# A change to a kernel

A Trainium2 kernel in Tile. Each change is traced through the code before it is run; then its result is given, and at the end why.

## The inputs

From the reference program:

~~~python
D_MODEL = 1024
BATCH = 1
SEQ = 256
DEPTH = 2
GRID_W = 64
CTX_LEN = 256
N_EVEN = (DEPTH + 1) // 2
N_ODD = DEPTH // 2
EPS = 1e-6
GLA_HEADS = 4
GLA_DK = D_MODEL // 16
GLA_DV = D_MODEL // 8
GLA_RANK = 16
GLA_TAU = 16.0
GLA_CHUNK = 64
ML_HEADS = 4
ML_D = D_MODEL // 8
ML_CONV = 3
ML_CHUNK = 64
D_INNER = 2 * D_MODEL
SSD_HEADDIM = 64
SSD_HEADS = D_INNER // SSD_HEADDIM
SSD_GROUPS = 4
SSD_HPG = SSD_HEADS // SSD_GROUPS
SSD_STATE = 128
SSD_CONV = 3
SSD_CHUNK = 128
D_FF = 2816
FFN_CONV = 3
GLA_QK = GLA_HEADS * GLA_DK
GLA_V = GLA_HEADS * GLA_DV
ML_W = ML_HEADS * ML_D
EVEN_SIZES = (GLA_QK, GLA_QK, GLA_V, GLA_V, ML_W, ML_W, ML_W, ML_W, 4 * ML_HEADS)
EVEN_IN = sum(EVEN_SIZES)
SSD_BC = SSD_GROUPS * SSD_STATE
SSD_CONV_CH = D_INNER + 2 * SSD_BC
ODD_SIZES = (D_INNER, SSD_CONV_CH, 2 * SSD_HEADS)
ODD_IN = sum(ODD_SIZES)
kernel_name = 'hybrid_gla_mlstm_ssd_prefix_dit'
~~~

## The kernel

This version passes the check below. Parts that the changes do not touch are left out, as marked.

~~~python
from contextlib import ExitStack
import numpy as np
import concourse.bass as bass
import concourse.tile as tile
from concourse import mybir
from concourse._compat import with_exitstack
F32 = mybir.dt.float32
F32R = mybir.dt.float32r
I32 = mybir.dt.int32
AF = mybir.ActivationFunctionType
ALU = mybir.AluOpType
AX = mybir.AxisListType
P = 128
D = 1024
KD = 8
TL = 256
T = 512
SEGS = ((0, 0, 256), (1, 256, 512))
EPS = 1e-6
PARTS = ((0, 0, 0, 256, 0, 0), (0, 1, 128, 256, 0, 256), (1, 0, 0, 128, 384, 0), (1, 1, 0, 256, 256, 128))
NEG = -1e30
ONACT = ((0, 0), (1, 1))
FF = 22
_off = {}
_n = 0
for _name, _w in (
    ("modb", 96), ("nmg", 16), ("nfg", 16), ("fng", 8), ("mcw", 24), ("mcb", 8), ("gab", 4),
# ... lines 28 to 32 left out
NPRM = _n
NFC = 44 * 10
class Ctx:
    pass
DBG = None
@with_exitstack
def block_kernel(ctx: ExitStack, tc: tile.TileContext, A: dict, out: bass.AP):
    nc = tc.nc
    PSUM = bass.MemoryType.PSUM
    v, s, g, te = nc.vector, nc.scalar, nc.gpsimd, nc.tensor
    def dump(name, ap):
        if DBG is not None and name in DBG:
            DBG[name](nc, name, ap)
    cp = ctx.enter_context(tc.tile_pool(name="cp", bufs=1))
    xp = ctx.enter_context(tc.tile_pool(name="xp", bufs=1))
    hp = ctx.enter_context(tc.tile_pool(name="hp", bufs=1))
    rawp = ctx.enter_context(tc.tile_pool(name="rawp", bufs=2))
    wp = ctx.enter_context(tc.tile_pool(name="wp", bufs=4))
    np_ = ctx.enter_context(tc.tile_pool(name="np_", bufs=2))
    psg = ctx.enter_context(tc.tile_pool(name="psg", bufs=4, space=PSUM))
    psm = ctx.enter_context(tc.tile_pool(name="psm", bufs=3, space=PSUM))
    psv = ctx.enter_context(tc.tile_pool(name="psv", bufs=1, space=PSUM))
    drp = ctx.enter_context(tc.tile_pool(name="drp", bufs=2, space=bass.MemoryType.DRAM))
    _u = [0]
    def nm(b):
        _u[0] += 1
        return f"{b}_{_u[0]}"
    def t2(shape=(P, T), dt=F32):
        return np_.tile(list(shape), dt, tag="t2", name=nm("t2"), bufs=6)
    def gps():
        return psg.tile([P, 512], F32, tag="g", name=nm("gps"))
    def vps():
        return psv.tile([P, 512], F32, tag="v", name=nm("vps"))
    def mps():
        return psm.tile([P, 512], F32, tag="m", name=nm("mps"))
    def load(src, shape, dt=F32, eng=None):
        n = nm("c")
        t = cp.tile(shape, dt, tag=n, name=n)
        (eng or nc.scalar).dma_start(out=t, in_=src)
        return t
    cv = load(A["cv"], [P, 16])
    prm = load(A["prm"], [P, NPRM])
    xT = [xp.tile([P, T], F32, tag=f"x{k}", name=f"x{k}") for k in range(KD)]
    def pc(name, i=0, n=1):
        o = _off[name] + i
        return prm[:, o:o + n]
    ones = cp.tile([P, 256], F32, tag="ones", name="ones")
    g.memset(ones, 1.0)
    def rsqrt(ss, scale, eps):
        n = ss.shape[-1]
        m, y, w = (np_.tile([P, 16], F32, tag=t, name=nm(t), bufs=2)[:, :n] for t in ("rm", "ry", "rw"))
        v.tensor_scalar(out=m, in0=ss, scalar1=scale, scalar2=eps, op0=ALU.mult, op1=ALU.add)
        v.tensor_scalar(out=w.bitcast(I32), in0=m.bitcast(I32), scalar1=1, scalar2=None, op0=ALU.logical_shift_right)
        v.tensor_scalar(out=y.bitcast(I32), in0=w.bitcast(I32), scalar1=-1.0, scalar2=1597463007.0, op0=ALU.mult, op1=ALU.add)
        for _ in range(3):
            v.tensor_tensor(out=w, in0=y, in1=y, op=ALU.mult)
            v.scalar_tensor_tensor(out=w, in0=w, scalar=-0.5, in1=m, op0=ALU.mult, op1=ALU.mult)
            v.scalar_tensor_tensor(out=y, in0=w, scalar=1.5, in1=y, op0=ALU.add, op1=ALU.mult)
        return y
    def colsum(sq, c=0, ps=None):
        nt = sq.shape[-1] // P
        ps = vps() if ps is None else ps
        for t in range(nt):
            te.matmul(out=ps[:, c + t:c + t + P], lhsT=sq[:, t * P:(t + 1) * P], rhs=ones[:, :P], start=True, stop=True)
        return ps[:, c:c + nt]
    def spread(col, out):
        nt = col.shape[-1]
        ps = vps()[:, :nt * P]
        for t in range(nt):
            te.transpose(ps[:, t * P:(t + 1) * P], col[:, t:t + 1].to_broadcast([P, P]), ident)
        s.copy(out=out, in_=ps)
    class Stream:
        def __init__(self, src, nblocks, fill=None, every=1, skip=0, ahead=1, pool=rawp, eng=lambda u: v):
            self.src, self.n, self.ahead = src, nblocks, ahead
            self.fill, self.every, self.skip, self.pool, self.eng = fill, every, skip, pool, eng
            self.raw = self.rawi = None
            self.units = {}
        def load(self, d):
            if self.rawi != d:
                w = min(16, self.n - d * 16) * P
                self.raw = self.pool.tile([P, 2048], F32, tag="raw", name=nm("raw"))
                nc.sync.dma_start(out=self.raw[:, :w if d else 1024], in_=self.src[d, :, :w if d else 1024])
                self.rawi = d
                if self.fill and d >= self.skip and (d - self.skip) % self.every == 0:
                    self.fill.pop(0)()
        def split(self, u):
            self.load(u // 2)
            if u == 1:
                nc.sync.dma_start(out=self.raw[:, 1024:], in_=self.src[0, :, 1024:])
            n = min(8, self.n - u * 8) * P
            o = (u % 2) * 1024
            hi = wp.tile([P, 1024], F32R, tag="wh", name=nm("wh"))
            lo = wp.tile([P, 1024], F32R, tag="wl", name=nm("wl"))
            rw = self.raw[:, o:o + n]
            s.activation(out=hi[:, :n], in_=rw, func=AF.Copy)
            self.eng(u).tensor_tensor(out=lo[:, :n], in0=rw, in1=hi[:, :n].bitcast(F32), op=ALU.subtract)
            self.units[u] = (hi, lo)
        def get(self, b):
            u = b // 8
            for x in range(u, min(u + 1 + self.ahead, (self.n + 7) // 8)):
                if x not in self.units:
                    self.split(x)
            return (*self.units[u], (b % 8) * P)
    def mm3(ps, lhi, llo, rhi, rlo, first, last):
        te.matmul(out=ps, lhsT=lhi, rhs=rhi, start=first, stop=False)
        te.matmul(out=ps, lhsT=llo, rhs=rhi, start=False, stop=False)
        te.matmul(out=ps, lhsT=lhi, rhs=rlo, start=False, stop=last)
    def gemm_f(st, b0, nk, acts, c0=0, c1=T, bank=gps, ks=None):
        ps = bank()[:, :c1 - c0]
        for k in range(nk) if ks is None else ks:
            hi, lo, c = st.get(b0 + k)
            ah, al = acts(k)
            mm3(ps, hi[:, c:c + P], lo[:, c:c + P], ah[:, c0:c1], al[:, c0:c1], k == 0, k == nk - 1)
        return ps
    def gemm_k(st, b0, nk, acts, spans, pss=None, ks=None):
        n = len(spans)
        pss = [gps()[:, :c1 - c0] for c0, c1 in spans] if pss is None else pss
        for k in range(nk) if ks is None else ks:
            for i, span in enumerate(spans):
                if span is None:
                    continue
                c0, c1 = span
                hi, lo, c = st.get(b0 + n * k + i)
                ah, al = acts(k)
                mm3(pss[i], hi[:, c:c + P], lo[:, c:c + P], ah[:, c0:c1], al[:, c0:c1], k == 0, k == nk - 1)
        return pss
    def gemm_t(st, b0, nk, acts, tiles):
        pss = [gps() for _ in tiles]
        for k in range(nk):
            hi, lo, c = st.get(b0 + 4 * k)
            ah, al = acts(k)
            for ps, t in zip(pss, tiles):
                sl = slice(t * P, (t + 1) * P)
                te.matmul(out=ps, lhsT=ah[:, sl], rhs=hi[:, c:c + 512], start=k == 0, stop=False)
                te.matmul(out=ps, lhsT=ah[:, sl], rhs=lo[:, c:c + 512], start=False, stop=False)
                te.matmul(out=ps, lhsT=al[:, sl], rhs=hi[:, c:c + 512], start=False, stop=k == nk - 1)
        return pss
    spad = cp.tile([P, KD, 32], F32, tag="spad", name="spad")
    g.memset(spad, 0.0)
    cth = cp.tile([P, 16], F32, tag="cth", name="cth")
# ... lines 173 to 175 left out
    ident = load(A["ident"], [P, P])
    comps = [[cp.tile([P, KD, 2], F32, tag=f"mod{l}_{i}", name=f"mod{l}_{i}") for i in range(6)] for l in range(2)]
    def mod_chunk(l, j, pool=rawp, psa=vps, tag="raw", n=2, bufs=None):
        ps = psa()
        w = KD // n
        for i in range(n):
            raw = pool.tile([P, w * 512], F32, tag=tag, name=nm("rawm"), bufs=bufs)
            nc.sync.dma_start(out=raw, in_=A["modw"][l, j, :, i * w * 512:(i + 1) * w * 512])
            for kk in range(w):
                k = i * w + kk
                te.matmul(out=ps[32 * (k % 4):32 * (k % 4) + 32, :], lhsT=spad[:, k, :], rhs=raw[:, kk * 512:(kk + 1) * 512],
                          start=k < 4, stop=k >= 4)
        mod_out(l, 4 * j, 4, ps, psa)
    def mod_part(q, pool, psa):
        ps = psa()[:, :256]
        raw = pool.tile([P, 2048], F32, tag="raw", name=nm("rawm"))
        nc.sync.dma_start(out=raw, in_=A["mods"][q])
        for k in range(KD):
            te.matmul(out=ps[32 * (k % 4):32 * (k % 4) + 32, :], lhsT=spad[:, k, :], rhs=raw[:, k * 256:(k + 1) * 256],
                      start=k < 4, stop=k >= 4)
        mod_out(0, 2 * q, 2, ps, psa)
    def mod_out(l, c, n, ps, psa):
        ev = t2((P, n * P))
        s.copy(out=ev, in_=ps)
        pt = psa()[:, :n * P].rearrange("p (a b) -> p a b", b=P)
# ... lines 201 to 206 left out
        v.tensor_tensor(out=dst, in0=dst, in1=col("modb", l * 48 + c), op=ALU.add)
        if i in (1, 4):
            v.scalar_tensor_tensor(out=dst, in0=dst, scalar=1.0, in1=col("nmg" if i == 1 else "nfg", l * 8 + k), op0=ALU.add, op1=ALU.mult)
    accs = np_.tile([P, T], F32, tag="acc", name="acc", bufs=1)
    class Norm:
        def __init__(self, c0, c1):
            self.c = slice(c0, c1)
            self.n = c1 - c0
            self.acc = accs[:, self.c]
        def add(self, k):
            sq = t2((P, self.n)) if k else self.acc
            s.activation(out=sq, in_=xT[k][:, self.c], func=AF.Square)
            if 0 < k < KD - 1:
                v.tensor_tensor(out=self.acc, in0=self.acc, in1=sq, op=ALU.add)
            if k == KD - 1:
                ps = vps()
                self.most = np_.tile([P, 4], F32, tag="most", name=nm("most"))[:, :self.n // P]
                v.tensor_copy(out=self.most, in_=colsum(self.acc, 0, ps))
                v.tensor_tensor(out=self.most, in0=colsum(sq, 256, ps), in1=self.most, op=ALU.add)
        def cols(self):
            return rsqrt(self.most, 1.0 / D, EPS)
        def row(self):
            r = np_.tile([P, T], F32, tag="rstd", name=nm("rstd"), bufs=1)[:, :self.n]
            spread(self.cols(), r)
            return r
    def norm_mod(l, comp_sh, comp_sc, segs, r, between=lambda k, acts: None, tiles=None):
        c0, c1 = segs[0][1], segs[-1][2]
        hs = [] if tiles is None else tiles
        sh, sc = comps[l][comp_sh], comps[l][comp_sc]
        acts = lambda k: hs[k]
        for k in range(KD):
            between(k, acts)
            y = t2()
            for ci, a, b in segs:
                v.scalar_tensor_tensor(out=y[:, a:b], in0=xT[k][:, a:b], scalar=sc[:, k, ci:ci + 1], in1=r[:, a - c0:b - c0],
                                       op0=ALU.mult, op1=ALU.mult)
            if tiles is None:
                hs.append(htiles(k))
            h_, l_ = hs[k]
            for ci, a, b in segs:
                s.activation(out=h_[:, a:b], in_=y[:, a:b], func=AF.Identity, bias=sh[:, k, ci:ci + 1])
            for ci, a, b in segs:
                v.scalar_tensor_tensor(out=l_[:, a:b], in0=y[:, a:b], scalar=sh[:, k, ci:ci + 1], in1=h_[:, a:b].bitcast(F32),
                                       op0=ALU.add, op1=ALU.subtract)
        return acts
    def htiles(k):
        return (hp.tile([P, T], F32R, tag=f"hh{k}", name=nm("hh")), hp.tile([P, T], F32R, tag=f"hl{k}", name=nm("hl")))
    def residual(l, comp, m, ps, segs, base=0):
        gt = comps[l][comp]
        for ci, a, b in segs:
            v.scalar_tensor_tensor(out=xT[m][:, a:b], in0=ps[:, a - base:b - base], scalar=gt[:, m, ci:ci + 1], in1=xT[m][:, a:b],
                                   op0=ALU.mult, op1=ALU.add)
    def conv_side(y, ps, w0, w2):
        n = ps.shape[-1] // 256
        yv, pv = y.rearrange("p (g t) -> p g t", t=256), ps.rearrange("p (g t) -> p g t", t=256)
        v.scalar_tensor_tensor(out=yv[:, :, 1:256], in0=pv[:, :, 0:255], scalar=w0, in1=yv[:, :, 1:256], op0=ALU.mult, op1=ALU.add)
        v.scalar_tensor_tensor(out=yv[:, :, 0:255], in0=pv[:, :, 1:256], scalar=w2, in1=yv[:, :, 0:255], op0=ALU.mult, op1=ALU.add)
    E = Ctx()
# ... lines 265 to 269 left out
    def warm(n, rhs):
        for _ in range(n):
            te.matmul(out=wps[:, :256], lhsT=ones[:, :P], rhs=rhs, start=True, stop=True)
    with tc.tile_pool(name="stp", bufs=6) as stp:
        warm(10, ones)
        nrm = Norm(0, T)
# ... lines 276 to 278 left out
        parts = lambda i: (mod_part(4 + i, stp, mps), mod_part(i, stp, mps))
# ... lines 280 to 285 left out
        def start(k, acts):
            if k in (2, 4, 6):
                parts(k // 2)
            if 0 < k < 7:
                gemm_k(W0, 0, KD, acts, [(0, T)] * 4, pss0, (k - 1,))
        acts = norm_mod(0, 0, 1, SEGS, r, start)
    fill0 = [lambda j=j: mod_chunk(0, j) for j in (4, 5, 8, 9, 6, 7)]
    fill1 = [lambda j=j: mod_chunk(1, j) for j in (3, 0, 1, 4, 5, 8, 9, 6, 7, 11)]
    E.fill0, E.W0 = fill0, W0
    nrm = Norm(0, T)
# ... lines 296 to 300 left out
    mod_chunk(1, 2, rawp, mps)
    acts = norm_mod(0, 3, 4, SEGS, r)
    with ExitStack() as st:
        hs, nrms = [], [Norm(a, b) for _, a, b in SEGS]
        def then(m, sgs):
            for sg in sgs:
                nrms[sg[0]].add(m)
                if m == KD - 1:
                    hs[:] = hs or [htiles(k) for k in range(KD)]
                    norm_mod(1, 0, 1, (sg,), nrms[sg[0]].row(), tiles=hs)
        conv_ffn(E, st, 0, acts, fill1[:-1], then)
    for k in range(KD):
        dump(f"x2_{k}", xT[k])
    with ExitStack() as st:
        nrm = Norm(256, T)
        odd_mixer(E, st, lambda k: hs[k], nrm.add)
    for k in range(KD):
        dump(f"x3_{k}", xT[k])
    with ExitStack() as st:
        r = nrm.row()
        mod_chunk(1, 10, rawp, mps)
        acts = norm_mod(1, 3, 4, SEGS[1:], r)
        op = st.enter_context(tc.tile_pool(name="outp", bufs=1))
        ot = op.tile([P, 2, D], F32, tag="ot", name="ot")
        def turn(k):
            y = op.tile([P, TL], F32, tag="yt", name=nm("yt"), bufs=2)
            s.activation(out=y, in_=xT[k][:, 256:T], func=AF.Copy, scale=pc("fng", k))
            pt = mps()
            for t in range(2):
                te.transpose(pt[:, t * P:(t + 1) * P], y[:, t * P:(t + 1) * P], ident)
            s.copy(out=ot[:, :, k * P:(k + 1) * P], in_=pt[:, :TL].rearrange("p (t n) -> p t n", n=P))
        nrm = Norm(256, T)
        def then(m, sgs):
            nrm.add(m)
            if 0 < m < KD - 1:
                turn(m - 1)
        conv_ffn(E, st, 1, acts, fill1[-1:], then)
        r = nrm.cols()
        turn(KD - 2)
        turn(KD - 1)
        for h in range(2):
            for t in range(2):
                y = ot[:, t, h * 512:(h + 1) * 512]
                if h == 0:
                    v.tensor_scalar(out=y, in0=y, scalar1=r[:, t:t + 1], scalar2=None, op0=ALU.mult)
                else:
                    s.activation(out=y, in_=y, func=AF.Copy, scale=r[:, t:t + 1])
                nc.sync.dma_start(out=out[t, :, h * 512:(h + 1) * 512], in_=y)
def even_mixer(E, st, acts, pss0, then):
    nc, tc, A = E.nc, E.tc, E.A
    v, s, g, te = E.v, E.s, E.g, E.te
    pc, nm, mps, dump, ident, ones = E.pc, E.nm, E.mps, E.dump, E.ident, E.ones
    W = E.W0
    W.fill, W.every, W.skip = E.fill0, 1, 2
    ep = st.enter_context(tc.tile_pool(name="ep", bufs=1))
    sp = st.enter_context(tc.tile_pool(name="sp", bufs=2))
    def T_(shape, tag, dt=F32, bufs=None, pool=None):
        return (pool or ep).tile(shape, dt, tag=tag, name=nm(tag), bufs=bufs or (2 if pool is sp else 1))
    def cl(n, shape, dt=F32):
        t = ep.tile(shape, dt, tag="c_" + n, name="c_" + n)
        nc.sync.dma_start(out=t, in_=A[n])
        return t
# ... lines 363 to 375 left out
    s.copy(out=qk[0][:, 1, :], in_=pss0[3])
    s.copy(out=qk[1][:, 1, :], in_=E.gemm_f(W, 32, KD, acts))
    LF = T_([64, T], "mk1")
# ... lines 379 to 382 left out
    LA = []
# ... lines 384 to 394 left out
    for _, m_ in logs:
        last = s.activation(out=m_, in_=m_, func=AF.Exp, scale=-1.0)
    with tc.issue_after(last.ins):
        for _, m_ in logs:
# ... lines 399 to 401 left out
    CF, CR = [], []
# ... lines 403 to 410 left out
    LI = Gs[0:64, :]
    M_ = T_([64, T], "mk2")
    B_ = T_([64, T], "mk3")
# ... lines 414 to 421 left out
    for _, a, e in SEGS:
        sc_(out=B_[fr, a:e], data0=ones[fr, :], data1=LF[fr, a:e], initial=0.0, op0=ALU.mult, op1=ALU.add)
        sc_(out=rv(B_, a, e), data0=ones[br, :], data1=rv(LF, a, e), initial=0.0, op0=ALU.mult, op1=ALU.add)
    PR = T_([64, T], "mq0")
    AW = T_([64, T], "mq1")
    v.tensor_tensor(out=PR, in0=B_, in1=M_, op=ALU.subtract)
    RQ = T_([P, T], "mq2")
# ... lines 429 to 435 left out
    prd = E.drp.tile([8, 768], F32, tag="prd", name="prd", bufs=1)
# ... lines 437 to 440 left out
    for t, ps in enumerate(E.gemm_t(W, 40, KD, acts, range(4))):
        s.copy(out=gv[:, t, :], in_=ps)
    sgg = [T_([P, T], f"sgg{h}") for h in range(4)]
    for h in range(4):
        ps = E.gemm_f(W, 72 + 8 * h, KD, acts)
# ... lines 446 to 450 left out
    RQT = T_([P, 4, P], "RQT")
    pt = mps().rearrange("p (a b) -> p a b", b=P)
    for a in range(4):
        te.transpose(pt[:, a, :], RQ[:, a * P:(a + 1) * P], ident)
    s.copy(out=RQT, in_=pt)
    wsT = T_([P, 2, 2, 32], "wsT")
    pt = mps()[:, :P].rearrange("p (a b) -> p a b", b=64)
    for a in range(2):
        te.transpose(pt[:, a, :], wz[:, a * P:(a + 1) * P], ident[:64, :64])
    s.copy(out=wsT.rearrange("p a d h -> p a (d h)"), in_=pt)
    def conv_silu(b0, ti, out):
        ps = E.gemm_f(W, b0, KD, acts)
        w = lambda i: pc("mcw", 3 * ti + i)
        y = E.t2()
        s.activation(out=y, in_=ps, func=AF.Identity, scale=w(1), bias=pc("mcb", ti))
        E.conv_side(y, ps, w(0), w(2))
        th = E.t2()
        s.activation(out=th, in_=y, func=AF.Tanh, scale=0.5)
        v.scalar_tensor_tensor(out=out, in0=th, scalar=1.0, in1=y, op0=ALU.add, op1=ALU.mult)
# ... lines 470 to 475 left out
    for j in range(2):
# ... lines 477 to 480 left out
        def scores(Q, K, sink, flip=0):
            pps = [mps().rearrange("p (a b) -> p a b", b=P) for _ in range(2)]
            for t in range(4):
                for par in range(2):
                    r = slice(64 * par, 64 * par + 64)
                    sl, so = slice(t * P, (t + 1) * P), slice((t ^ flip) * P, ((t ^ flip) + 1) * P)
                    te.matmul(out=pps[par][:, t, :], lhsT=K[r, so], rhs=Q[r, sl], start=True, stop=True)
            for par in range(2):
                sink(par, pps[par])
        def masked(n):
            m = lev[:, n * P:(n + 1) * P].unsqueeze(1).to_broadcast([P, 4, P])
            return lambda par, pp: v.copy_predicated(out=att[par], mask=m, data=pp)
        idb = ident.unsqueeze(1).to_broadcast([P, 4, P])
        scores(q, k, lambda par, pp: v.scalar_tensor_tensor(out=att[par], in0=pp, scalar=2.0, in1=idb, op0=ALU.mult, op1=ALU.mult))
        for n in range(8):
# ... lines 496 to 498 left out
            EX = T_([P, 2, T], "b4", pool=sp, bufs=4)
# ... lines 500 to 516 left out
            Q, K = EX[:, 0, :], EX[:, 1, :]
# ... lines 518 to 524 left out
        KE = E.t2((P, 2, 256))
# ... lines 526 to 528 left out
        QI = E.t2((P, 2, 256))
# ... lines 530 to 534 left out
        pt = mps().rearrange("p (a b) -> p a b", b=P)
# ... lines 536 to 538 left out
        KT = E.t2((P, 4, P))
        s.copy(out=KT, in_=pt)
# ... lines 541 to 544 left out
        S = E.t2((P, 2, 256))
        v.tensor_tensor(out=S, in0=pst, in1=hblk.unsqueeze(1).to_broadcast([P, 2, 256]), op=ALU.mult)
        og = T_([P, 2, 2, 2, P], "b4", pool=sp, bufs=4)
        for sg in range(2):
# ... lines 549 to 573 left out
    QS = 0.25 * P ** -0.5
    hmp = [T_([P, 2, T], "qk", bufs=2) for _ in range(2)]
    hm = [hmp[h // 2][:, h % 2, :].rearrange("p (t n) -> p t n", n=P) for h in range(4)]
    def head(h):
        PB = T_([P, 2, T], "b4", pool=sp, bufs=4)
# ... lines 579 to 582 left out
        pt = mps()[:, :256].rearrange("p (a b) -> p a b", b=P)
# ... lines 584 to 594 left out
        C = E.t2((P, 2, 129))
        s.copy(out=C.rearrange("p d n -> p (d n)"), in_=pc_)
        v.tensor_tensor(out=qa, in0=qa, in1=mq[h][:, 256:512].unsqueeze(1).to_broadcast([P, 2, 256]), op=ALU.mult)
        for sg in range(2):
# ... lines 599 to 602 left out
            X = T_([P, 2, 384], "b4", pool=sp, bufs=4)
# ... lines 604 to 633 left out
        sq = E.t2((P, 4, P))
        s.activation(out=sq, in_=hm[h], func=AF.Square)
        ss = T_([P, 4], "ssm", pool=sp)
        v.tensor_reduce(out=ss, in_=sq, axis=AX.X, op=ALU.add)
        ss = E.rsqrt(ss, 1.0 / P, 4 * EPS)
        v.tensor_tensor(out=hm[h], in0=hm[h], in1=ss.unsqueeze(2).to_broadcast([P, 4, P]), op=ALU.mult)
        h_, l_ = E.htiles(4 + h)
        pt = mps()
# ... lines 642 to 647 left out
    hh, hl = [], []
    def gates():
        for t, ps in enumerate(E.gemm_t(W, 200, KD, acts, range(4))):
            s.activation(out=mo[:, t, :], in_=ps, func=AF.Tanh, scale=0.5)
        for h in range(4):
            h_, l_ = E.htiles(h)
            s.activation(out=h_, in_=sgg[h], func=AF.Copy)
            v.tensor_tensor(out=l_, in0=sgg[h], in1=h_.bitcast(F32), op=ALU.subtract)
            hh.append(h_)
            hl.append(l_)
# ... lines 658 to 671 left out
    WO = E.Stream(A["wout0"], 64)
    oa = lambda k: (hh[k], hl[k])
    for m, ps in enumerate(E.gemm_k(WO, 0, KD, oa, [(0, T)] * 4)):
        E.residual(0, 2, m, ps, SEGS)
        then(m)
    for m in range(4, KD):
        E.residual(0, 2, m, E.gemm_f(WO, 8 * m, KD, oa), SEGS)
        then(m)
def conv_ffn(E, st, l, acts, fill, then):
    nc, tc, A = E.nc, E.tc, E.A
    v, s, g = E.v, E.s, E.g
    nm = E.nm
    full = l == 0
    n = T if full else TL
    c0 = T - n
    lo = n - TL
    segs = SEGS if full else SEGS[1:]
    fp = st.enter_context(tc.tile_pool(name="fp", bufs=1))
    fs = st.enter_context(tc.tile_pool(name="fs", bufs=6))
    ur = st.enter_context(tc.tile_pool(name="ur", bufs=2))
    fcw = fp.tile([P, NFC], F32, tag="fcw", name=nm("fcw"))
    nc.scalar.dma_start(out=fcw, in_=A["fcw"][l])
    up = E.Stream(A[f"up{l}"], 44 * KD, fill, 1, 2 if full else 7, pool=ur, eng=lambda u: g)
    def centre(ps, ti):
        y = fs.tile([P, n], F32, tag="y", name=nm("y"))
        s.activation(out=y, in_=ps, func=AF.Identity, scale=fcw[:, ti * 10 + 4:ti * 10 + 5], bias=fcw[:, ti * 10 + 9:ti * 10 + 10])
        return y, ps, ti
    def around(y, ps, ti):
        def stt(o, i, wi):
            v.scalar_tensor_tensor(out=o, in0=i, scalar=fcw[:, ti * 10 + wi:ti * 10 + wi + 1], in1=o, op0=ALU.mult, op1=ALU.add)
        if full:
            stt(y[:, 1:256], ps[:, 0:255], 3)
            stt(y[:, 0:255], ps[:, 1:256], 5)
        yg, ug = (t[:, lo:].rearrange("p (r c) -> p r c", c=64) for t in (y, ps))
        for dy in (-1, 0, 1):
            for dx in (-1, 0, 1):
                if dy == dx == 0:
                    continue
                r0, r1, q0, q1 = max(0, -dy), 4 - max(0, dy), max(0, -dx), 64 - max(0, dx)
                stt(yg[:, r0:r1, q0:q1], ug[:, r0 + dy:r1 + dy, q0 + dx:q1 + dx], 3 * (dy + 1) + dx + 1)
        return y
    ep = g if full else v
    first = []
    def project(j):
        if j == 0:
            banks = (E.gps, E.mps, E.gps, E.mps) if full else (E.gps,) * 2
            first.extend(E.gemm_k(up, 0, KD, acts, [(c0, T)] * len(banks), [b()[:, :n] for b in banks]))
        if 2 * j < len(first):
            pg, pa = first[2 * j:2 * j + 2]
        elif not full:
            both = E.mps()
            pg = E.gemm_f(up, 16 * j, KD, acts, c0, T, lambda: both)
            pa = E.gemm_f(up, 16 * j + 8, KD, acts, c0, T, lambda: both[:, n:])
        else:
            bg, ba = {per - 2: (E.mps, E.mps), per - 1: (E.mps, E.vps)}.get(j % per, (E.gps, E.mps))
            pg = E.gemm_f(up, 16 * j, KD, acts, c0, T, bg)
            pa = E.gemm_f(up, 16 * j + 8, KD, acts, c0, T, ba)
        return centre(pg, FF + j), centre(pa, j)
    nh = 2 if full else 1
    per = FF // nh
    dn = E.Stream(A[f"dn{l}"], FF * KD, eng=lambda u: g if u * 8 % (per * KD) < per * 4 else v)
    LAG = 4
    for hf in range(nh):
        hm = []
        b0 = hf * per * KD
        oa = lambda k: hm[k]
        pss, done = None, 0
        part = lambda: None
        nxt = project(hf * per)
        for jj in range(per):
            j = hf * per + jj
            cg, ca = nxt
            if jj < per - 1:
                nxt = project(j + 1)
            ready = jj - 1 if jj == per - 2 else (jj - LAG) // 2 * 2 if not full else 0
            if ready > done:
                pss = E.gemm_k(dn, b0, per, oa, [(0, n)] * 4, pss, range(done, ready))
                done = ready
            if jj == per - 2 and not full:
                ps4 = E.gemm_f(dn, b0 + 4 * done, per, oa, 0, n, E.mps, range(done))
            yg = around(*cg)
            s.activation(out=yg, in_=yg, func=AF.Silu)
            part()
            ya = around(*ca)
            ep.tensor_tensor(out=ya, in0=ya, in1=yg, op=ALU.mult)
            h_ = fp.tile([P, n], F32R, tag=f"mh{jj}", name=nm("mh"))
            l_ = fp.tile([P, n], F32R, tag=f"ml{jj}", name=nm("ml"))
            s.activation(out=h_, in_=ya, func=AF.Copy)
            part = lambda ya=ya, h_=h_, l_=l_: ep.tensor_tensor(out=l_, in0=ya, in1=h_.bitcast(F32), op=ALU.subtract)
            hm.append((h_, l_))
        part()
        last = hf == nh - 1
        for m, ps in enumerate(E.gemm_k(dn, b0 if full else b0 + done, per, oa, [(0, n)] * 4, pss, range(done, per))):
            E.residual(l, 5, m, ps, segs, c0)
            if last:
                then(m, segs)
        for m in range(4, KD - 2 if full and last else KD):
            if m == 4 and not full:
                ps = E.gemm_f(dn, b0 + 4 * per, per, oa, 0, n, lambda: ps4, range(done, per))
            else:
                ps = E.gemm_f(dn, b0 + m * per, per, oa, 0, n)
            E.residual(l, 5, m, ps, segs, c0)
            if last:
                then(m, segs)
        if full and last:
            for sg in segs:
                for m in (KD - 2, KD - 1):
                    E.residual(l, 5, m, E.gemm_f(dn, b0 + m * per, per, oa, sg[1], sg[2]), (sg,), sg[1])
                    then(m, (sg,))
def odd_mixer(E, st, acts, then):
    nc, tc, A = E.nc, E.tc, E.A
    v, s, g, te = E.v, E.s, E.g, E.te
    pc, nm, mps, dump, ident, ones = E.pc, E.nm, E.mps, E.dump, E.ident, E.ones
    W = E.Stream(A["win1"], 41 * KD)
    op = st.enter_context(tc.tile_pool(name="op", bufs=1))
    sp = st.enter_context(tc.tile_pool(name="osp", bufs=2))
    def T_(shape, tag, bufs=None, pool=None):
        return (pool or op).tile(shape, F32, tag=tag, name=nm(tag), bufs=bufs or (2 if pool is sp else 1))
    tri = T_([P, 512], "tri")
    nc.scalar.dma_start(out=tri, in_=A["tri01"])
    pss = [E.gps() for _ in range(4)]
# ... lines 793 to 796 left out
    pss[2] = pss[2][:, 256:T]
    ps = pss[0]
    def conv_silu(b0, ti, out, c0):
        ps = pss[b0 // 8] if b0 < 32 else E.gemm_f(W, b0, KD, acts, c0, T)
        w = lambda i: pc("scw", 3 * ti + i)
        y = E.t2()[:, :T - c0]
        s.activation(out=y, in_=ps, func=AF.Identity, scale=w(1), bias=pc("scb", ti))
        E.conv_side(y, ps, w(0), w(2))
        th = E.t2()[:, :T - c0]
        s.activation(out=th, in_=y, func=AF.Tanh, scale=0.5)
        v.scalar_tensor_tensor(out=out, in0=th, scalar=1.0, in1=y, op0=ALU.add, op1=ALU.mult)
# ... lines 808 to 812 left out
        pt = mps()[:, :256].rearrange("p (a b) -> p a b", b=P)
# ... lines 814 to 844 left out
    for _, a, e in SEGS:
# ... lines 846 to 848 left out
    crd, erd = (E.drp.tile([64, 256], F32, tag=t, name=t, bufs=1) for t in ("crd", "erd"))
# ... lines 850 to 860 left out
    s.copy(out=nd[0:64, :], in_=cum[:, 256:T])
# ... lines 862 to 865 left out
    pt = mps()
# ... lines 867 to 872 left out
    s.copy(out=tok, in_=pv)
    s.copy(out=wet, in_=pw)
# ... lines 875 to 880 left out
    psq = None
    def project(i):
        xx = T_([P, T], "xx", pool=sp)
        conv_silu(72 + 16 * i, i, xx, 0)
        psz = E.gemm_f(W, 80 + 16 * i, KD, acts, 256, T)
        sz = T_([P, TL], "sz", bufs=3, pool=sp)
        th = E.t2((P, TL))
        s.activation(out=th, in_=psz, func=AF.Tanh, scale=0.5)
        v.scalar_tensor_tensor(out=sz, in0=th, scalar=1.0, in1=psz, op0=ALU.add, op1=ALU.mult)
        return xx, sz
    Z = {}
    def tokens(i):
        xx = Z[i][0]
        pt = mps().rearrange("p (a h n) -> p a h n", a=4, h=2)
# ... lines 895 to 905 left out
        S = T_([P, 2, P], "S", pool=sp)
        s.copy(out=S, in_=pst.rearrange("p (d n) -> p d n", d=2))
# ... lines 908 to 910 left out
    def decays(i):
        R = T_([P, 2, 2, TL], "R", pool=sp)
        for d in range(2):
            nc.sync.dma_start(out=R[:, d], in_=crd[32 * d + 2 * i:32 * d + 2 * i + 2, :].unsqueeze(0).to_broadcast([P, 2, TL]))
        G = T_([P, 2, 2, 384], "G", pool=sp)
# ... lines 916 to 925 left out
        CE = T_([P, 2, TL], "CE", pool=sp)
# ... lines 927 to 929 left out
    def inter(i):
        xx, sz, xd, S, u = Z[i]
        G, CE = Z[i, 0]
        pyi = ibank().rearrange("p (d t) -> p d t", d=2)
        for d in range(2):
            te.matmul(out=pyi[:, d, :], lhsT=S[:, d, :], rhs=cl[i // 4], start=True, stop=True)
        v.tensor_tensor(out=CE, in0=CE, in1=pyi, op=ALU.mult)
        g.tensor_tensor(out=CE[:, 0, :], in0=CE[:, 0, :], in1=CE[:, 1, :], op=ALU.add)
        g.tensor_tensor(out=u, in0=u, in1=CE[:, 0, :], op=ALU.add)
    def outputs(i):
        nonlocal psq
        xx, sz, xd, S, u = Z.pop(i)
        G, CE = Z.pop((i, 0))
        py = ybank()[:, :256]
# ... lines 944 to 951 left out
        sq = E.t2((P, TL))
# ... lines 953 to 961 left out
    def start(i):
        Z[i] = [*project(i)]
# ... lines 964 to 976 left out
    WO = E.Stream(A["wout1"], 128)
    oa = lambda k: hs[k]
    for m, ps in enumerate(E.gemm_k(WO, 0, 16, oa, [(0, TL)] * 4)):
        E.residual(1, 2, m, ps, SEGS[1:], 256)
        then(m)
    for m in range(4, KD):
        E.residual(1, 2, m, E.gemm_f(WO, 16 * m, 16, oa, 0, TL), SEGS[1:], 256)
        then(m)
def blocks_f(w, ms):
    return [w[k * P:(k + 1) * P, m * P:(m + 1) * P] for m in ms for k in range(w.shape[0] // P)]
def blocks_k(w, ms):
    return [w[k * P:(k + 1) * P, m * P:(m + 1) * P] for k in range(w.shape[0] // P) for m in ms]
def blocks_kf(w):
    return blocks_k(w, range(4)) + blocks_f(w, range(4, 8))
def blocks_t(w, c0):
    return [w[k * P:(k + 1) * P, c0 + a * P:c0 + (a + 1) * P] for k in range(w.shape[0] // P) for a in range(4)]
def pack(blocks):
    n = (len(blocks) + 15) // 16
    a = np.zeros((n, P, 16, P), np.float32)
    for i, b in enumerate(blocks):
        a[i // 16, :, i % 16, :] = b
    return a.reshape(n, P, 16 * P)
def cols(vv):
    return np.ascontiguousarray(np.asarray(vv).reshape(-1, P).T)
def layout(inp):
    f = {k: np.asarray(a) for k, a in inp.items()}
    A = {}
    xx = np.concatenate([f["ctx"][0], f["x"][0]], 0)
    A["x"] = xx.T.reshape(KD, P, T).transpose(1, 0, 2).reshape(P, KD * T)
    A["cv"] = np.stack([f["c_ctx"], f["c"][0]], -1).reshape(KD, P, 2).transpose(1, 0, 2).reshape(P, 16)
    A["mods"] = f["mod_w"][0][:, :2048].reshape(KD, P, 8, 256).transpose(2, 1, 0, 3).reshape(8, P, 2048)
    A["modw"] = f["mod_w"].reshape(2, KD, P, 12, 512).transpose(0, 3, 2, 1, 4).reshape(2, 12, P, 4096)
    prm = np.zeros((P, NPRM), np.float32)
    def put(name, a, i=0):
        prm[:a.shape[0], _off[name] + i:_off[name] + i + a.shape[1]] = a
    for l in range(2):
        put("modb", cols(f["mod_b"][l]), 48 * l)
        put("nmg", cols(f["norm_mix_g"][l]), 8 * l)
        put("nfg", cols(f["norm_ffn_g"][l]), 8 * l)
    put("fng", cols(f["final_norm_g"]))
    put("mcw", f["ml_conv_w"][0].reshape(3, 8, P).transpose(2, 1, 0).reshape(P, 24))
    put("mcb", cols(f["ml_conv_b"][0]))
    put("gab", f["gla_ab"][0].reshape(4, P).T)
    gb = f["ml_gate_b"][0].reshape(4, 4)
    gcol = np.zeros((P, 1), np.float32)
    for q, r in ((0, 0), (2, 1), (1, 2), (3, 3)):
        gcol[32 * q:32 * q + 4, 0] = gb[r]
    put("gateb", gcol)
    put("gng", cols(f["gla_norm_g"][0]))
    put("mng", cols(f["ml_norm_g"][0]))
    put("scw", f["ssd_conv_w"][0].reshape(3, 24, P).transpose(2, 1, 0).reshape(P, 72))
    put("scb", cols(f["ssd_conv_b"][0]))
    put("dtb", f["ssd_dt_bias"][0].reshape(64, 1))
    put("alog", f["ssd_a_log"][0].reshape(64, 1))
    put("ssd", cols(np.repeat(f["ssd_d"][0], 64)))
    put("sng", cols(f["ssd_norm_g"][0]))
    A["prm"] = prm
    fc = np.zeros((2, P, 44, 10), np.float32)
    for l in range(2):
        fc[l, :, :, :9] = f["ffn_conv_w"][l].reshape(9, 44, P).transpose(2, 1, 0)
        fc[l, :, :, 9] = cols(f["ffn_conv_b"][l])
    A["fcw"] = fc.reshape(2, P, NFC)
    w = f["even_w_in"][0]
    a1 = f["gla_a1"][0]
    gq, gk, gv, gg, mq, mk, mv, mo, mg = np.split(w, np.cumsum([256, 256, 512, 512, 512, 512, 512, 512]), axis=1)
    G = np.zeros((D, P), np.float32)
    for q, r in ((0, 0), (2, 1), (1, 2), (3, 3)):
        G[:, 32 * q:32 * q + 4] = mg[:, 4 * r:4 * r + 4]
    for d in range(2):
        G[:, 32 * d + 16:32 * d + 32] = a1[d]
    bl = blocks_k(np.concatenate([G, gq, gk[:, :P]], 1), range(4)) + blocks_f(gk, [1]) + blocks_t(gv, 0) + blocks_f(gg, range(4))
    for h in range(4):
        bl += blocks_f(mq, [h]) + blocks_f(mk, [h])
# ... lines 1050 to 1056 left out
    for l in range(2):
        up = f["ffn_w_up"][l]
        nf = 2 if l == 0 else 1
        A[f"up{l}"] = pack(blocks_k(up, [m for j in range(nf) for m in (FF + j, j)]) + blocks_f(up, [m for j in range(nf, FF) for m in (FF + j, j)]))
        dn = f["ffn_w_down"][l]
        if l == 0:
            A["dn0"] = pack([b for w in (dn[:11 * P], dn[11 * P:]) for b in blocks_kf(w)])
        else:
            parts = dn[:19 * P], dn[19 * P:]
            A["dn1"] = pack([b for w in parts for b in blocks_k(w, range(4)) + blocks_f(w, [4])] + blocks_f(dn, range(5, 8)))
# ... lines 1067 to 1069 left out
    dtp[:, :64] = dt
    bl = blocks_k(np.concatenate([dtp, b[:, :P], c[:, :P], b[:, P:2 * P]], 1), range(4)) + blocks_f(c, [1])
    for j in (2, 3):
        bl += blocks_f(b, [j]) + blocks_f(c, [j])
    for j in range(16):
        bl += blocks_f(xs, [j]) + blocks_f(z, [j])
# ... lines 1076 to 1083 left out
    on = np.ones((P, P), bool)
# ... lines 1085 to 1092 left out
def kernel(**inputs):
    import concourse.bacc as _bacc
    from concourse.bass_utils import run_bass_kernel_spmd as _run
    arrays = {f"in_{k}": a for k, a in layout(inputs).items()}
    nc = _bacc.Bacc("TRN2", target_bir_lowering=False, num_devices=1)
    A = {k[3:]: nc.dram_tensor(k, a.shape, mybir.dt.from_np(a.dtype), kind="ExternalInput").ap() for k, a in arrays.items()}
    out = nc.dram_tensor("out_0", (2, P, D), F32, kind="ExternalOutput").ap()
    with tile.TileContext(nc) as tc:
        block_kernel(tc, A, out)
    r = _run(nc, [arrays], core_ids=[0])
    return np.asarray(r.results[0]["out_0"]).reshape(1, TL, D)
~~~

## The check

Each version is built for the chip and then run in the instruction-level simulator with its race detector on. The run must end, and the outputs must be finite and agree with the reference within bounds. A version can fail by a data race, a semaphore race, a deadlock, NaN or inf, wrong values, a read of memory that it has not written, or a refusal by the build. The simulator fills memory that was never written with NaN and refuses most reads of bytes that still belong to an earlier tile. Tile gives a tile its slot at its first write; tiles of one tag take their slots in the order in which the code first writes them, while other ready work may be reordered; a deadlock over slots is found when the kernel is built.

## Change 1, to the kernel above

~~~diff
--- before.py
+++ after.py
@@ -24,7 +24,7 @@
 _off = {}
 _n = 0
 for _name, _w in (
-    ("modb", 96), ("nmg", 16), ("nfg", 16), ("fng", 8), ("mcw", 24), ("mcb", 8), ("gab", 4),
+    ("modb", 96), ("nmg", 16), ("nfg", 16), ("mcw", 24), ("mcb", 8), ("gab", 4),
     ("gateb", 1), ("gng", 4), ("mng", 4), ("scw", 72), ("scb", 24), ("dtb", 1), ("alog", 1),
     ("ssd", 16), ("sng", 16),
 ):
@@ -308,7 +308,7 @@
                 if m == KD - 1:
                     hs[:] = hs or [htiles(k) for k in range(KD)]
                     norm_mod(1, 0, 1, (sg,), nrms[sg[0]].row(), tiles=hs)
-        conv_ffn(E, st, 0, acts, fill1[:-1], then)
+        conv_ffn(E, st, acts, fill1[:-1], then)
     for k in range(KD):
         dump(f"x2_{k}", xT[k])
     with ExitStack() as st:
@@ -320,32 +320,7 @@
         r = nrm.row()
         mod_chunk(1, 10, rawp, mps)
         acts = norm_mod(1, 3, 4, SEGS[1:], r)
-        op = st.enter_context(tc.tile_pool(name="outp", bufs=1))
-        ot = op.tile([P, 2, D], F32, tag="ot", name="ot")
-        def turn(k):
-            y = op.tile([P, TL], F32, tag="yt", name=nm("yt"), bufs=2)
-            s.activation(out=y, in_=xT[k][:, 256:T], func=AF.Copy, scale=pc("fng", k))
-            pt = mps()
-            for t in range(2):
-                te.transpose(pt[:, t * P:(t + 1) * P], y[:, t * P:(t + 1) * P], ident)
-            s.copy(out=ot[:, :, k * P:(k + 1) * P], in_=pt[:, :TL].rearrange("p (t n) -> p t n", n=P))
-        nrm = Norm(256, T)
-        def then(m, sgs):
-            nrm.add(m)
-            if 0 < m < KD - 1:
-                turn(m - 1)
-        conv_ffn(E, st, 1, acts, fill1[-1:], then)
-        r = nrm.cols()
-        turn(KD - 2)
-        turn(KD - 1)
-        for h in range(2):
-            for t in range(2):
-                y = ot[:, t, h * 512:(h + 1) * 512]
-                if h == 0:
-                    v.tensor_scalar(out=y, in0=y, scalar1=r[:, t:t + 1], scalar2=None, op0=ALU.mult)
-                else:
-                    s.activation(out=y, in_=y, func=AF.Copy, scale=r[:, t:t + 1])
-                nc.sync.dma_start(out=out[t, :, h * 512:(h + 1) * 512], in_=y)
+        last_ffn(E, st, acts, fill1[-1:], out)
 def even_mixer(E, st, acts, pss0, then):
     nc, tc, A = E.nc, E.tc, E.A
     v, s, g, te = E.v, E.s, E.g, E.te
@@ -677,32 +652,25 @@
     for m in range(4, KD):
         E.residual(0, 2, m, E.gemm_f(WO, 8 * m, KD, oa), SEGS)
         then(m)
-def conv_ffn(E, st, l, acts, fill, then):
-    nc, tc, A = E.nc, E.tc, E.A
-    v, s, g = E.v, E.s, E.g
-    nm = E.nm
-    full = l == 0
-    n = T if full else TL
-    c0 = T - n
-    lo = n - TL
-    segs = SEGS if full else SEGS[1:]
-    fp = st.enter_context(tc.tile_pool(name="fp", bufs=1))
-    fs = st.enter_context(tc.tile_pool(name="fs", bufs=6))
-    ur = st.enter_context(tc.tile_pool(name="ur", bufs=2))
-    fcw = fp.tile([P, NFC], F32, tag="fcw", name=nm("fcw"))
-    nc.scalar.dma_start(out=fcw, in_=A["fcw"][l])
-    up = E.Stream(A[f"up{l}"], 44 * KD, fill, 1, 2 if full else 7, pool=ur, eng=lambda u: g)
-    def centre(ps, ti):
-        y = fs.tile([P, n], F32, tag="y", name=nm("y"))
-        s.activation(out=y, in_=ps, func=AF.Identity, scale=fcw[:, ti * 10 + 4:ti * 10 + 5], bias=fcw[:, ti * 10 + 9:ti * 10 + 10])
+class Conv:
+    def __init__(self, E, st, l, n):
+        self.E, self.n, self.lo = E, n, n - TL
+        self.fp = st.enter_context(E.tc.tile_pool(name="fp", bufs=1))
+        self.fs = st.enter_context(E.tc.tile_pool(name="fs", bufs=6))
+        self.fcw = self.fp.tile([P, NFC], F32, tag="fcw", name=E.nm("fcw"))
+        E.nc.scalar.dma_start(out=self.fcw, in_=E.A["fcw"][l])
+    def centre(self, ps, ti):
+        y = self.fs.tile([P, self.n], F32, tag="y", name=self.E.nm("y"))
+        c = ti * 10
+        self.E.s.activation(out=y, in_=ps, func=AF.Identity, scale=self.fcw[:, c + 4:c + 5], bias=self.fcw[:, c + 9:c + 10])
         return y, ps, ti
-    def around(y, ps, ti):
+    def around(self, y, ps, ti):
         def stt(o, i, wi):
-            v.scalar_tensor_tensor(out=o, in0=i, scalar=fcw[:, ti * 10 + wi:ti * 10 + wi + 1], in1=o, op0=ALU.mult, op1=ALU.add)
-        if full:
+            self.E.v.scalar_tensor_tensor(out=o, in0=i, scalar=self.fcw[:, ti * 10 + wi:ti * 10 + wi + 1], in1=o, op0=ALU.mult, op1=ALU.add)
+        if self.lo:
             stt(y[:, 1:256], ps[:, 0:255], 3)
             stt(y[:, 0:255], ps[:, 1:256], 5)
-        yg, ug = (t[:, lo:].rearrange("p (r c) -> p r c", c=64) for t in (y, ps))
+        yg, ug = (t[:, self.lo:].rearrange("p (r c) -> p r c", c=64) for t in (y, ps))
         for dy in (-1, 0, 1):
             for dx in (-1, 0, 1):
                 if dy == dx == 0:
@@ -710,28 +678,37 @@
                 r0, r1, q0, q1 = max(0, -dy), 4 - max(0, dy), max(0, -dx), 64 - max(0, dx)
                 stt(yg[:, r0:r1, q0:q1], ug[:, r0 + dy:r1 + dy, q0 + dx:q1 + dx], 3 * (dy + 1) + dx + 1)
         return y
-    ep = g if full else v
+    def tile(self, cg, ca, ep, part, slot, bufs=1):
+        s, n = self.E.s, self.n
+        yg = self.around(*cg)
+        s.activation(out=yg, in_=yg, func=AF.Silu)
+        part()
+        ya = self.around(*ca)
+        ep.tensor_tensor(out=ya, in0=ya, in1=yg, op=ALU.mult)
+        h_ = self.fp.tile([P, n], F32R, tag=f"mh{slot}", name=self.E.nm("mh"), bufs=bufs)
+        l_ = self.fp.tile([P, n], F32R, tag=f"ml{slot}", name=self.E.nm("ml"), bufs=bufs)
+        s.activation(out=h_, in_=ya, func=AF.Copy)
+        return (h_, l_), lambda: ep.tensor_tensor(out=l_, in0=ya, in1=h_.bitcast(F32), op=ALU.subtract)
+def conv_ffn(E, st, acts, fill, then):
+    v, g = E.v, E.g
+    cv = Conv(E, st, 0, T)
+    ur = st.enter_context(E.tc.tile_pool(name="ur", bufs=2))
+    up = E.Stream(E.A["up0"], 44 * KD, fill, 1, 2, pool=ur, eng=lambda u: g)
     first = []
+    per = FF // 2
+    dn = E.Stream(E.A["dn0"], FF * KD, eng=lambda u: g if u * 8 % (per * KD) < per * 4 else v)
+    LAG = 4
     def project(j):
         if j == 0:
-            banks = (E.gps, E.mps, E.gps, E.mps) if full else (E.gps,) * 2
-            first.extend(E.gemm_k(up, 0, KD, acts, [(c0, T)] * len(banks), [b()[:, :n] for b in banks]))
+            first.extend(E.gemm_k(up, 0, KD, acts, [(0, T)] * 4, [b() for b in (E.gps, E.mps, E.gps, E.mps)]))
         if 2 * j < len(first):
             pg, pa = first[2 * j:2 * j + 2]
-        elif not full:
-            both = E.mps()
-            pg = E.gemm_f(up, 16 * j, KD, acts, c0, T, lambda: both)
-            pa = E.gemm_f(up, 16 * j + 8, KD, acts, c0, T, lambda: both[:, n:])
         else:
             bg, ba = {per - 2: (E.mps, E.mps), per - 1: (E.mps, E.vps)}.get(j % per, (E.gps, E.mps))
-            pg = E.gemm_f(up, 16 * j, KD, acts, c0, T, bg)
-            pa = E.gemm_f(up, 16 * j + 8, KD, acts, c0, T, ba)
-        return centre(pg, FF + j), centre(pa, j)
-    nh = 2 if full else 1
-    per = FF // nh
-    dn = E.Stream(A[f"dn{l}"], FF * KD, eng=lambda u: g if u * 8 % (per * KD) < per * 4 else v)
-    LAG = 4
-    for hf in range(nh):
+            pg = E.gemm_f(up, 16 * j, KD, acts, 0, T, bg)
+            pa = E.gemm_f(up, 16 * j + 8, KD, acts, 0, T, ba)
+        return cv.centre(pg, FF + j), cv.centre(pa, j)
+    for hf in range(2):
         hm = []
         b0 = hf * per * KD
         oa = lambda k: hm[k]
@@ -739,45 +716,119 @@
         part = lambda: None
         nxt = project(hf * per)
         for jj in range(per):
-            j = hf * per + jj
             cg, ca = nxt
             if jj < per - 1:
-                nxt = project(j + 1)
-            ready = jj - 1 if jj == per - 2 else (jj - LAG) // 2 * 2 if not full else 0
+                nxt = project(hf * per + jj + 1)
+            ready = jj - 1 if jj == per - 2 else (jj - LAG) // 2 * 2
             if ready > done:
-                pss = E.gemm_k(dn, b0, per, oa, [(0, n)] * 4, pss, range(done, ready))
+                pss = E.gemm_k(dn, b0, per, oa, [(0, T)] * 4, pss, range(done, ready))
                 done = ready
-            if jj == per - 2 and not full:
-                ps4 = E.gemm_f(dn, b0 + 4 * done, per, oa, 0, n, E.mps, range(done))
-            yg = around(*cg)
-            s.activation(out=yg, in_=yg, func=AF.Silu)
-            part()
-            ya = around(*ca)
-            ep.tensor_tensor(out=ya, in0=ya, in1=yg, op=ALU.mult)
-            h_ = fp.tile([P, n], F32R, tag=f"mh{jj}", name=nm("mh"))
-            l_ = fp.tile([P, n], F32R, tag=f"ml{jj}", name=nm("ml"))
-            s.activation(out=h_, in_=ya, func=AF.Copy)
-            part = lambda ya=ya, h_=h_, l_=l_: ep.tensor_tensor(out=l_, in0=ya, in1=h_.bitcast(F32), op=ALU.subtract)
-            hm.append((h_, l_))
+            h, part = cv.tile(cg, ca, g, part, jj)
+            hm.append(h)
         part()
-        last = hf == nh - 1
-        for m, ps in enumerate(E.gemm_k(dn, b0 if full else b0 + done, per, oa, [(0, n)] * 4, pss, range(done, per))):
-            E.residual(l, 5, m, ps, segs, c0)
+        last = hf == 1
+        for m, ps in enumerate(E.gemm_k(dn, b0, per, oa, [(0, T)] * 4, pss, range(done, per))):
+            E.residual(0, 5, m, ps, SEGS)
             if last:
-                then(m, segs)
-        for m in range(4, KD - 2 if full and last else KD):
-            if m == 4 and not full:
-                ps = E.gemm_f(dn, b0 + 4 * per, per, oa, 0, n, lambda: ps4, range(done, per))
+                then(m, SEGS)
+        for m in range(4, KD - 2 if last else KD):
+            E.residual(0, 5, m, E.gemm_f(dn, b0 + m * per, per, oa), SEGS)
+            if last:
+                then(m, SEGS)
+    for sg in SEGS:
+        for m in (KD - 2, KD - 1):
+            E.residual(0, 5, m, E.gemm_f(dn, b0 + m * per, per, oa, sg[1], sg[2]), (sg,), sg[1])
+            then(m, (sg,))
+def last_ffn(E, st, acts, fill, out):
+    nc, tc, A = E.nc, E.tc, E.A
+    v, s, g, te = E.v, E.s, E.g, E.te
+    nm = E.nm
+    cv = Conv(E, st, 1, TL)
+    ur = st.enter_context(tc.tile_pool(name="ur", bufs=2))
+    lp = st.enter_context(tc.tile_pool(name="lp", bufs=1))
+    up = E.Stream(A["up1"], 44 * KD, fill, 1, 3, pool=ur, eng=lambda u: g)
+    dn = E.Stream(A["dn1"], FF * KD, eng=lambda u: g)
+    LAG = 4
+    fng = lp.tile([P, D], F32, tag="fng", name="fngr")
+    nc.scalar.dma_start(out=fng, in_=A["fngr"].to_broadcast([P, D]))
+    xt = lp.tile([P, 2, D], F32, tag="xt", name="xt")
+    gate = lp.tile([P, D], F32, tag="gate", name="gate")
+    acc = [E.gps() for _ in range(4)]
+    def turn(k):
+        for t in range(2):
+            pt = E.vps()
+            for a in range(4):
+                te.transpose(pt[:, a * P:(a + 1) * P], E.xT[k + a][:, 256 + t * P:256 + (t + 1) * P], E.ident)
+            s.copy(out=xt[:, t, k * P:(k + 4) * P], in_=pt)
+    def gates(k):
+        E.spread(E.comps[1][5][:, k:k + 4, 1], gate[:, k * P:(k + 4) * P])
+    more = {2: lambda: turn(0), 4: lambda: turn(4), 11: lambda: gates(0), 13: lambda: gates(4)}
+    def project(j):
+        if j == 0:
+            pg, pa = E.gemm_k(up, 0, KD, acts, [(256, T)] * 2, [E.mps()[:, :TL] for _ in range(2)])
+        else:
+            both = E.mps()
+            pg = E.gemm_f(up, 16 * j, KD, acts, 256, T, lambda: both)
+            pa = E.gemm_f(up, 16 * j + 8, KD, acts, 256, T, lambda: both[:, TL:])
+        return cv.centre(pg, FF + j), cv.centre(pa, j)
+    hm = []
+    def down(k, ts=(0, 1), halves=(0, 1)):
+        hi, lo, _ = dn.get(KD * k)
+        h_, l_ = hm[k]
+        for t in ts:
+            sl = slice(t * P, (t + 1) * P)
+            for hf in halves:
+                ps, c = acc[2 * t + hf], slice(hf * 512, hf * 512 + 512)
+                te.matmul(out=ps, lhsT=h_[:, sl], rhs=hi[:, c], start=k == 0, stop=False)
+                te.matmul(out=ps, lhsT=h_[:, sl], rhs=lo[:, c], start=False, stop=False)
+                te.matmul(out=ps, lhsT=l_[:, sl], rhs=hi[:, c], start=False, stop=k == FF - 1)
+    part = lambda: None
+    nxt = project(0)
+    for j in range(FF):
+        cg, ca = nxt
+        if j < FF - 1:
+            nxt = project(j + 1)
+        if j >= LAG:
+            down(j - LAG)
+        if j in more:
+            more[j]()
+        h, part = cv.tile(cg, ca, v, part, "", LAG + 2)
+        hm.append(h)
+    part()
+    ss = lp.tile([P, 4], F32, tag="ss", name="ss")
+    def add(t, hf):
+        c = slice(hf * 512, hf * 512 + 512)
+        y = E.t2()
+        v.tensor_tensor(out=y, in0=acc[2 * t + hf], in1=gate[:, c], op=ALU.mult)
+        v.tensor_tensor(out=xt[:, t, c], in0=xt[:, t, c], in1=y, op=ALU.add)
+        sq = E.t2()
+        s.activation(out=sq, in_=xt[:, t, c], func=AF.Square, accum_out=ss[:, 2 * t + hf:2 * t + hf + 1])
+        (g if hf == 0 else v).tensor_tensor(out=xt[:, t, c], in0=xt[:, t, c], in1=fng[:, c], op=ALU.mult)
+    def norm(t):
+        v.tensor_tensor(out=ss[:, 2 * t:2 * t + 1], in0=ss[:, 2 * t:2 * t + 1], in1=ss[:, 2 * t + 1:2 * t + 2], op=ALU.add)
+        r = E.rsqrt(ss[:, 2 * t:2 * t + 1], 1.0 / D, EPS)
+        for hf in range(2):
+            y = xt[:, t, hf * 512:(hf + 1) * 512]
+            if hf == 0:
+                s.activation(out=y, in_=y, func=AF.Copy, scale=r)
             else:
-                ps = E.gemm_f(dn, b0 + m * per, per, oa, 0, n)
-            E.residual(l, 5, m, ps, segs, c0)
-            if last:
-                then(m, segs)
-        if full and last:
-            for sg in segs:
-                for m in (KD - 2, KD - 1):
-                    E.residual(l, 5, m, E.gemm_f(dn, b0 + m * per, per, oa, sg[1], sg[2]), (sg,), sg[1])
-                    then(m, (sg,))
+                v.tensor_scalar(out=y, in0=y, scalar1=r, scalar2=None, op0=ALU.mult)
+            nc.sync.dma_start(out=out[t, :, hf * 512:(hf + 1) * 512], in_=y)
+    k0 = FF - LAG
+    for k in range(k0, FF - 1):
+        down(k, (0,))
+    down(k0, (1,))
+    down(FF - 1, (0,))
+    add(0, 0)
+    add(0, 1)
+    for k in range(k0 + 1, FF):
+        down(k, (1,), (0,))
+    norm(0)
+    add(1, 0)
+    for k in range(k0 + 1, FF):
+        down(k, (1,), (1,))
+    add(1, 1)
+    norm(1)
 def odd_mixer(E, st, acts, then):
     nc, tc, A = E.nc, E.tc, E.A
     v, s, g, te = E.v, E.s, E.g, E.te
@@ -1013,7 +1064,6 @@
         put("modb", cols(f["mod_b"][l]), 48 * l)
         put("nmg", cols(f["norm_mix_g"][l]), 8 * l)
         put("nfg", cols(f["norm_ffn_g"][l]), 8 * l)
-    put("fng", cols(f["final_norm_g"]))
     put("mcw", f["ml_conv_w"][0].reshape(3, 8, P).transpose(2, 1, 0).reshape(P, 24))
     put("mcb", cols(f["ml_conv_b"][0]))
     put("gab", f["gla_ab"][0].reshape(4, P).T)
@@ -1036,6 +1086,7 @@
         fc[l, :, :, :9] = f["ffn_conv_w"][l].reshape(9, 44, P).transpose(2, 1, 0)
         fc[l, :, :, 9] = cols(f["ffn_conv_b"][l])
     A["fcw"] = fc.reshape(2, P, NFC)
+    A["fngr"] = f["final_norm_g"].reshape(1, D)
     w = f["even_w_in"][0]
     a1 = f["gla_a1"][0]
     gq, gk, gv, gg, mq, mk, mv, mo, mg = np.split(w, np.cumsum([256, 256, 512, 512, 512, 512, 512, 512]), axis=1)
@@ -1062,8 +1113,7 @@
         if l == 0:
             A["dn0"] = pack([b for w in (dn[:11 * P], dn[11 * P:]) for b in blocks_kf(w)])
         else:
-            parts = dn[:19 * P], dn[19 * P:]
-            A["dn1"] = pack([b for w in parts for b in blocks_k(w, range(4)) + blocks_f(w, [4])] + blocks_f(dn, range(5, 8)))
+            A["dn1"] = pack(blocks_k(dn, range(8)))
     w = f["ssd_w_in"][0]
     z, xs, b, c, dt = np.split(w, np.cumsum([2048, 2048, 512, 512]), axis=1)
     dtp = np.zeros((D, P), np.float32)
~~~

### Trace

1. The hunks in order.
 - Parameter table: `fng` leaves, so later offsets and `NPRM` shrink by 8.
 - Main body: `conv_ffn` loses its `l` argument. The final section (`outp` pool, `ot`, `yt`, `turn`, last `Norm`) goes, and `last_ffn` takes its place.
 - `Conv` class: `centre`, `around` and the gating move into methods, with pools `fp` and `fs`, and tags `mh{slot}`/`ml{slot}` with a `bufs` argument.
 - `conv_ffn`: now layer 0 only, with banks from `gps`/`mps`/`vps`. The `ready` expression is rewritten, and the closing residual loop moves out of the `hf` loop.
 - `last_ffn`: new. It holds four `gps` banks in `acc`, one `vps` per transpose group, pool `lp`, and a token-major down projection.
 - `layout`: `put("fng", ...)` goes, `A["fngr"]` is new, and `A["dn1"]` is packed as `blocks_k(dn, range(8))`.

2. Parameter table. `pc("fng", k)` stood only in the removed `turn`, among the printed lines. `_off` and `NPRM` are recomputed by the same loop, so host and kernel stay consistent. `fngr` is written as `reshape(1, D)` and read as `to_broadcast([P, D])`, 1024 values on both sides.

3. `Conv.tile`. Does the returned lambda capture the wrong tiles? `ya`, `h_`, `l_` are locals of each call, so each lambda keeps its own. The pending one runs at `part()` inside the next call, and the last at the `part()` after the loop. Layer 0 passes `jj` as slot with `bufs=1`, giving 11 tags of each kind, reused by the second half as before.

4. `conv_ffn`, the `ready` line. The old text was `jj - 1 if jj == per - 2 else (jj - LAG) // 2 * 2 if not full else 0`. Conditional expressions nest to the right, so it reads: at `jj == per - 2`, `jj - 1`; otherwise the lagged value only if `not full`; otherwise 0. For layer 0, `full` was true, so `ready` stayed 0 until jj = 9. The new text, `jj - 1 if jj == per - 2 else (jj - LAG) // 2 * 2`, drops the `else 0`. Layer 0 therefore gets the lagged schedule that only the last layer had. Question: do the PSUM banks allow it?

5. Values with `per = 11`, `LAG = 4`:
 - jj = 0: (-4)//2*2 = -4, not above `done` = 0.
 - jj = 4 and 5: 0.
 - jj = 6: 2, so `if ready > done` holds and `gemm_k(dn, b0, per, oa, [(0, T)] * 4, pss, range(0, 2))` runs with `pss` None.
 `gemm_k` then takes `[gps()[:, :c1 - c0] for c0, c1 in spans]`, four tiles of 512 columns from `psg`, which has `bufs=4`. Each is a full 2 KiB bank, and all four are written in this call.

6. Who else takes `gps` in that window? `project(j)` picks `{per - 2: (E.mps, E.mps), per - 1: (E.mps, E.vps)}.get(j % per, (E.gps, E.mps))`. Only j%11 = 9 and 10 avoid `gps`. At jj = 6, `project(7)` has already been written before the down projection, so its `pg` has its slot. At jj = 7 the loop calls `project(8)`; 8 is not in the dictionary, so `pg` is a fresh `gps()` tile, first written after the four `pss` tiles.

7. First, can the `pss` tiles get their slots at all? The older `pg` tiles of jj = 6 and 7 are read by `centre` and `around`, which depend on no `pss` value. They release, so the four `pss` tiles can come to hold every `psg` slot.

8. When is a `pss` slot released? Its last readers are `E.residual(0, 5, m, ps, SEGS)` after the jj loop, fed by `gemm_k(..., pss, range(done, per))`. That call runs k up to 10 and reads `hm[8]`. `hm[8]` comes from `cv.tile(cg, ca, ...)` on the output of `project(8)`. So `pg` of j = 8 waits for a bank of `pss`, the release of `pss` waits for the residual, the residual waits for the matmul with k = 8, and that waits for `pg` of j = 8.

9. Could reordering break the ring? Tiles of tag `g` are first written in code order, so `pg` of j = 8 cannot take a slot ahead of `pss`. Letting it go first would be the only exit. No other pool serves that tag. The old schedule escaped because its `pss` was taken at jj = 9, after `project(10)` was written, and projections 9 and 10 use only `mps` and `vps`. The ring is closed on every schedule, in the first half, hf = 0.

10. The moved tail loop: `b0`, `oa` and `hm` keep their hf = 1 values after the loop, so indices match the old ones. It closes.

11. `last_ffn`, PSUM: `acc` takes the four `gps` banks, but its projections use only `mps` and its transposes only `vps`. `both` holds two 256-column groups in sequence, the first complete before the second's `start`. The Trainium skill's PSUM page says `first_mm` clears bits and not data, so the first result survives. Each `acc` bank carries one group, with `start` at k = 0.

12. `last_ffn`, weight slots: in code order, the tail's `down(18..21)` keep dn units 18 to 21 live together. Tags `wh`/`wl` have four slots, and the last allocations are unit 43 of up, then dn 17, 18, 19, 20, 21. Unit 21 takes the slot of 17, whose reads ended at j = 21. It fits exactly. `mh` has 6 slots, and tile j reuses that of j-6, read at iteration j-2.

13. `last_ffn`, data: `blocks_k(dn, range(8))` puts row block k in unit k, columns 0 to 1023, as `down` indexes it. `gates(4)` at j = 13 reads component 5 after chunk 11, popped when up tile d = 3 loads. The body of `mod_out` is partly left out. `E.spread`, `E.xT` and `E.comps` need attributes set in lines left out, so nothing is concluded about them. `ss` columns are written by `accum_out` before `norm` reads them. SBUF falls: `mh`/`ml` go from 44 tiles of 1 KiB to 12, against about 6 KiB more in `lp` than in `outp`.

14. Weighing. The rewrite of the last layer shows no fault in the printed lines. The lost `else 0` in layer 0 makes the four down-projection accumulators take all of `psg` at jj = 6, while `project(8)` still needs one of those banks to feed the same accumulators. That cycle holds on every schedule and is met while slots are assigned, before any value is computed. The forecast is a deadlock over PSUM slots, found when the kernel is built.

Verdict before the run: it deadlocks (chance of passing: 3 in 100).

### Result

The version deadlocked.

~~~text
DeadlockException: Deadlock detected!
Tile gps_729_4064 (needed by I-4069, InstMatmult from kernel.py::137) is waiting for a slot of tag 'g' of pool 'psg' (bufs=4); all of that tag's slots are held by gps_718_3999, gps_719_4000, gps_720_4001, gps_721_4002.
Tile mps_764_4318 (needed by I-4323, InstMatmult from kernel.py::137) is waiting for a slot of tag 'm' of pool 'psm' (bufs=3); all of that tag's slots are held by mps_732_4093, mps_745_4176, mps_748_4205.
Tile raw_816_4809 (needed by I-4810, InstDMACopy from kernel.py::114) is waiting for a slot of tag 'raw' of pool 'ur' (bufs=2); all of that tag's slots are held by raw_768_4348, raw_807_4745.
Tile raw_791_4591 (needed by I-4592, InstDMACopy from kernel.py::114) is waiting for a slot of tag 'raw' of pool 'rawp' (bufs=2); all of that tag's slots are held by raw_775_4410, raw_784_4521.
Tile wh_782_4493 (needed by I-4495, InstActivation from kernel.py::127) is waiting for a slot of tag 'wh' of pool 'wp' (bufs=4); all of that tag's slots are held by wh_714_3967, wh_755_4230, wh_769_4350, wh_776_4412.
If the tiles on a line above must be live at the same time, raise bufs= for their tag or give some of them another tag.
  line 1150, in kernel: with tile.TileContext(nc) as tc:
~~~

## Trying a fix

Steps 4 to 9 found it: gps_718 to gps_721 are the four `pss` banks taken at jj = 6, gps_729 is `pg` of `project(8)`, and `psg` has bufs=4. The repair must restore layer 0's `else 0`; a fifth bank would exceed PSUM's eight.

~~~diff
--- before.py
+++ after.py
@@ -720,5 +720,5 @@
             if jj < per - 1:
                 nxt = project(hf * per + jj + 1)
-            ready = jj - 1 if jj == per - 2 else (jj - LAG) // 2 * 2
+            ready = jj - 1 if jj == per - 2 else 0
             if ready > done:
                 pss = E.gemm_k(dn, b0, per, oa, [(0, T)] * 4, pss, range(done, ready))
~~~

`pss` is now first written at jj = 9, after `project(10)`, and projections 9 and 10 use only `mps` and `vps`, so no later `gps` tile stands between the accumulators and their residuals. The risk is a fault in `last_ffn` that the deadlock hid: its `acc` takes all of `psg`, but nothing else there does, and four weight slots cover units 18 to 21. The attributes of `E` resolved during tracing, and `accum_out` remains the least certain point. Chance of passing: 90 in 100.

The patched version passed the check.

The run confirms that the restored `else 0` ends the deadlock and that the hidden `last_ffn` passes too, `accum_out` included; the patched version was not run on a chip. The patch cures the fault for the check. It gives up layer 0's earlier down projection, which the kernel before the change did not have, and leaves `LAG = 4` unused in `conv_ffn`. The word "must" in the try is too strong: the bank dictionary in `project` is another place to mend, untested.

## Why change 1 failed

The deciding rule is Tile's, as stated with the check: a tile gets its slot at its first write, and tiles of one tag are first written in code order. A slot then comes free only after its tile's last access, for the four `pss` tiles here the residual's read. Before the change, layer 0 took the four accumulators only once the projections still needing `psg` in that half had been written.

On a chip. The build stops while the instructions are being ordered, so no program exists and nothing reaches a chip.

The trace in hindsight. The forecast of a deadlock was right, and by the right cause. Steps 4 to 9 decided it and hold: the message names four holders of tag `g` and a later tile waiting for a slot.

Steps 11 to 13 left `last_ffn` without a fault. The patched version keeps that code, so its run settles for the check the four-slot weight tail, the `mh`/`ml` reuse and the attributes `E.spread`, `E.xT` and `E.comps`. Step 13 drew no conclusion on those attributes, and it left `mod_out` open, whose lines are partly left out. Step 2 relied on the parameter loop, also partly left out.

To carry over. When a conditional expression is specialised for one case, evaluate the old one with that case's values and compare trip by trip. Where a change makes tiles such as accumulators take their slots earlier, check which later producers of their inputs still need a slot of the same tag.
